# Fox attention: two alternating transposed-probability buffers and a re-staggered turn/exp/values schedule

A Trainium2 kernel in raw Bass, reviewed for correctness before it was run.

## The reference

~~~python
import jax, jax.numpy as jnp
from jax import lax
import numpy as np
D_MODEL = 1024
BATCH = 1
SEQ = 1024
DEPTH = 1
FOX_HEAD_DIM = 64
FOX_WIDTH = D_MODEL // 2
FOX_HEADS = FOX_WIDTH // FOX_HEAD_DIM
Q_BLOCK = 128
MLSTM_HEADS = 4
MLSTM_WIDTH = D_MODEL // 2
MLSTM_HEAD_DIM = MLSTM_WIDTH // MLSTM_HEADS
CONV_WIDTH = 4
CHUNK = 128
D_FF = -(-8 * D_MODEL // (3 * 256)) * 256
EPS = 1e-6
IN_SPLIT_SIZES = (
    FOX_WIDTH, FOX_WIDTH, FOX_WIDTH, FOX_HEADS,
    MLSTM_WIDTH, MLSTM_WIDTH, MLSTM_WIDTH, MLSTM_HEADS, MLSTM_HEADS,
    MLSTM_WIDTH,
    D_MODEL, D_MODEL,
)
IN_WIDTH = sum(IN_SPLIT_SIZES)
kernel_name = 'fox_mlstm_gated_hybrid_block'
def rms_norm(x, g):
    xf = x.astype(jnp.float32)
    y = xf * lax.rsqrt(jnp.mean(xf * xf, axis=-1, keepdims=True) + EPS)
    return (y * g.astype(jnp.float32)).astype(x.dtype)
def head_layer_norm(x, g):
    B, S, H, d = x.shape
    xf = x.astype(jnp.float32)
    mu = jnp.mean(xf, axis=-1, keepdims=True)
    xc = xf - mu
    y = xc * lax.rsqrt(jnp.mean(xc * xc, axis=-1, keepdims=True) + EPS)
    return y.reshape(B, S, H * d) * g.astype(jnp.float32)
def causal_conv_silu(u, w, b):
    S = u.shape[1]
    up = jnp.pad(u, ((0, 0), (CONV_WIDTH - 1, 0), (0, 0)))
    y = b + sum(w[j] * up[:, j:j + S] for j in range(CONV_WIDTH))
    return jax.nn.silu(y)
def fox_attention(q, k, v, logf):
    B, S, H, d = q.shape
    nb = S // Q_BLOCK
    scale = d ** -0.5
    c = jnp.cumsum(logf, axis=1).transpose(0, 2, 1)
    q_blocks = q.reshape(B, nb, Q_BLOCK, H, d).transpose(1, 0, 2, 3, 4)
    c_blocks = c.reshape(B, H, nb, Q_BLOCK).transpose(2, 0, 1, 3)
    k_pos = jnp.arange(S)
    def block(args):
        qi, ci, bi = args
        s = jnp.einsum('bqhd,bkhd->bhqk', qi, k).astype(jnp.float32) * scale
        s = s + ci[..., :, None] - c[:, :, None, :]
        q_pos = bi * Q_BLOCK + jnp.arange(Q_BLOCK)
        s = jnp.where(k_pos[None, :] <= q_pos[:, None], s, -jnp.inf)
        p = jax.nn.softmax(s, axis=-1).astype(v.dtype)
        return jnp.einsum('bhqk,bkhd->bqhd', p, v)
    out = lax.map(block, (q_blocks, c_blocks, jnp.arange(nb)))
    return out.transpose(1, 0, 2, 3, 4).reshape(B, S, H, d)
def mlstm_chunkwise(q, k, v, logi, logf):
    B, S, H, d = q.shape
    nc = S // CHUNK
    f32 = jnp.float32
    def to_chunks(t):
        return t.astype(f32).reshape(B, nc, CHUNK, H, -1).transpose(1, 0, 3, 2, 4)
    qc = to_chunks(q)
    kc = to_chunks(k) * (d ** -0.5)
    vc = to_chunks(v)
    ic = to_chunks(logi[..., None])[..., 0]
    fc = to_chunks(logf[..., None])[..., 0]
    causal = jnp.tril(jnp.ones((CHUNK, CHUNK), dtype=bool))
    def step(carry, inp):
        C, n, m = carry
        qi, ki, vi, li, lf = inp
        b = jnp.cumsum(lf, axis=-1)
        a = b + m[..., None]
        D = jnp.where(causal, b[..., :, None] - b[..., None, :] + li[..., None, :], -jnp.inf)
        m_t = jnp.maximum(a, jnp.max(D, axis=-1))
        w_inter = jnp.exp(a - m_t)
        w_intra = jnp.exp(D - m_t[..., None])
        s = jnp.einsum('bhtd,bhsd->bhts', qi, ki) * w_intra
        num = w_inter[..., None] * jnp.einsum('bhvk,bhtk->bhtv', C, qi) + jnp.einsum('bhts,bhsv->bhtv', s, vi)
        den = w_inter * jnp.einsum('bhk,bhtk->bht', n, qi) + jnp.sum(s, axis=-1)
        h = num / jnp.maximum(jnp.abs(den), jnp.exp(-m_t))[..., None]
        m_new = m_t[..., -1]
        w_state = jnp.exp(b[..., -1:] - b + li - m_new[..., None])
        decay = jnp.exp(b[..., -1] + m - m_new)
        C_new = decay[..., None, None] * C + jnp.einsum('bhs,bhsv,bhsk->bhvk', w_state, vi, ki)
        n_new = decay[..., None] * n + jnp.einsum('bhs,bhsk->bhk', w_state, ki)
        return (C_new, n_new, m_new), h
    init = (jnp.zeros((B, H, d, d), f32), jnp.zeros((B, H, d), f32), jnp.zeros((B, H), f32))
    _, h = lax.scan(step, init, (qc, kc, vc, ic, fc))
    return h.transpose(1, 0, 3, 2, 4).reshape(B, S, H, d)
def hybrid_mixer(x, g_mix, w_in, b_fox_f, g_q_fox, g_k_fox, conv_w, conv_b,
                 b_mlstm_i, b_mlstm_f, g_mlstm_h, w_fox_out, w_mlstm_out, w_o):
    B, S, _ = x.shape
    h = rms_norm(x, g_mix)
    proj = h @ w_in
    split_points = [int(p) for p in np.cumsum(IN_SPLIT_SIZES)[:-1]]
    (qa, ka, va, fa, qb, kb, vb, ib, fb, ob, ga, gb) = jnp.split(proj, split_points, axis=-1)
    qa = rms_norm(qa.reshape(B, S, FOX_HEADS, FOX_HEAD_DIM), g_q_fox)
    ka = rms_norm(ka.reshape(B, S, FOX_HEADS, FOX_HEAD_DIM), g_k_fox)
    va = va.reshape(B, S, FOX_HEADS, FOX_HEAD_DIM)
    logf_a = jax.nn.log_sigmoid((fa + b_fox_f).astype(jnp.float32))
    ya = fox_attention(qa, ka, va, logf_a).reshape(B, S, FOX_WIDTH)
    qkb = causal_conv_silu(jnp.concatenate([qb, kb], axis=-1), conv_w, conv_b)
    qb, kb = jnp.split(qkb, 2, axis=-1)
    qb = qb.reshape(B, S, MLSTM_HEADS, MLSTM_HEAD_DIM)
    kb = kb.reshape(B, S, MLSTM_HEADS, MLSTM_HEAD_DIM)
    vb = vb.reshape(B, S, MLSTM_HEADS, MLSTM_HEAD_DIM)
    logi_b = (ib + b_mlstm_i).astype(jnp.float32)
    logf_b = jax.nn.log_sigmoid((fb + b_mlstm_f).astype(jnp.float32))
    hb = mlstm_chunkwise(qb, kb, vb, logi_b, logf_b)
    yb = (head_layer_norm(hb, g_mlstm_h) * jax.nn.sigmoid(ob.astype(jnp.float32))).astype(x.dtype)
    merged = jax.nn.sigmoid(ga) * (ya @ w_fox_out) + jax.nn.sigmoid(gb) * (yb @ w_mlstm_out)
    return merged @ w_o
def swiglu_ffn(x, g_ffn, w_gate, w_up, w_down):
    h = rms_norm(x, g_ffn)
    return (jax.nn.silu(h @ w_gate) * (h @ w_up)) @ w_down
def setup_inputs(seed: int = 0) -> dict:
    key = jax.random.key(seed)
    ks = jax.random.split(key, 20)
    def nrm(k, shape, scale):
        return jax.random.normal(k, shape, jnp.float32) * scale
    return {
        'x': nrm(ks[0], (BATCH, SEQ, D_MODEL), 1.0),
        'g_mix': 1.0 + nrm(ks[1], (DEPTH, D_MODEL), 0.02),
        'w_in': nrm(ks[2], (DEPTH, D_MODEL, IN_WIDTH), D_MODEL ** -0.5),
        'b_fox_f': jnp.linspace(1.0, 4.0, FOX_HEADS)[None, :] + nrm(ks[3], (DEPTH, FOX_HEADS), 0.01),
        'g_q_fox': 1.0 + nrm(ks[4], (DEPTH, FOX_HEAD_DIM), 0.02),
        'g_k_fox': 1.0 + nrm(ks[5], (DEPTH, FOX_HEAD_DIM), 0.02),
        'conv_w': nrm(ks[6], (DEPTH, CONV_WIDTH, 2 * MLSTM_WIDTH), CONV_WIDTH ** -0.5),
        'conv_b': nrm(ks[7], (DEPTH, 2 * MLSTM_WIDTH), 0.01),
        'b_mlstm_i': nrm(ks[8], (DEPTH, MLSTM_HEADS), 0.1),
        'b_mlstm_f': jnp.linspace(3.0, 6.0, MLSTM_HEADS)[None, :] + nrm(ks[9], (DEPTH, MLSTM_HEADS), 0.01),
        'g_mlstm_h': 1.0 + nrm(ks[10], (DEPTH, MLSTM_WIDTH), 0.02),
        'w_fox_out': nrm(ks[11], (DEPTH, FOX_WIDTH, D_MODEL), FOX_WIDTH ** -0.5),
        'w_mlstm_out': nrm(ks[12], (DEPTH, MLSTM_WIDTH, D_MODEL), MLSTM_WIDTH ** -0.5),
        'w_o': nrm(ks[13], (DEPTH, D_MODEL, D_MODEL), D_MODEL ** -0.5),
        'g_ffn': 1.0 + nrm(ks[14], (DEPTH, D_MODEL), 0.02),
        'w_gate': nrm(ks[15], (DEPTH, D_MODEL, D_FF), D_MODEL ** -0.5),
        'w_up': nrm(ks[16], (DEPTH, D_MODEL, D_FF), D_MODEL ** -0.5),
        'w_down': nrm(ks[17], (DEPTH, D_FF, D_MODEL), D_FF ** -0.5),
    }
def reference(x, g_mix, w_in, b_fox_f, g_q_fox, g_k_fox, conv_w, conv_b, b_mlstm_i, b_mlstm_f,
              g_mlstm_h, w_fox_out, w_mlstm_out, w_o, g_ffn, w_gate, w_up, w_down):
    for l in range(DEPTH):
        x = x + hybrid_mixer(x, g_mix[l], w_in[l], b_fox_f[l], g_q_fox[l], g_k_fox[l], conv_w[l], conv_b[l],
                             b_mlstm_i[l], b_mlstm_f[l], g_mlstm_h[l], w_fox_out[l], w_mlstm_out[l], w_o[l])
        x = x + swiglu_ffn(x, g_ffn[l], w_gate[l], w_up[l], w_down[l])
    return x
_drawn_inputs = setup_inputs
def setup_inputs(seed=0):
    import zlib
    import numpy as np
    out = dict(_drawn_inputs(seed))
    spreads = {}
    factors = {'g_mix': 3.843,
     'g_q_fox': 8.0,
     'g_k_fox': 8.0,
     'conv_b': 64.0,
     'b_mlstm_i': 64.0,
     'g_mlstm_h': 8.0,
     'g_ffn': 4.064}
    for name, (base, spread) in spreads.items():
        noise = np.random.default_rng([zlib.crc32(name.encode()), seed]).standard_normal(out[name].shape)
        drawn = base * np.exp(spread * noise) if base else spread * noise
        out[name] = __import__('jax').numpy.asarray(drawn.astype(out[name].dtype))
    for name, factor in factors.items():
        out[name] = (out[name] * factor).astype(out[name].dtype)
    return out
~~~

## The kernel before

This version passed the check below.

Parts that the change does not touch are left out, as marked.

~~~python
from contextlib import ExitStack
import numpy as np
import concourse.bass as bass
from concourse import mybir
F32 = mybir.dt.float32
F32R = mybir.dt.float32r
BF16 = mybir.dt.bfloat16
ACT = mybir.ActivationFunctionType
ALU = mybir.AluOpType
AX_X = mybir.AxisListType.X
P = 128
SEQ = 1024
D_MODEL = 1024
KT = D_MODEL // P
TT = SEQ // P
HALF = SEQ // 2
FOX_HEADS, FOX_DIM = 8, 64
FOX_WIDTH = FOX_HEADS * FOX_DIM
PAIRS = FOX_HEADS // 2
ML_HEADS, ML_DIM = 4, 128
ML_WIDTH = ML_HEADS * ML_DIM
CHUNK = 128
CHUNKS = SEQ // CHUNK
TAPS = 4
D_FF = 2816
FT = D_FF // P
EPS = 1e-6
MASKED = -1e30
LOWEST = -3e38
COL = {}
# ... lines 31 to 36 left out
IN_WIDTH = _at
ROW_FA, ROW_IB, ROW_FB = 0, 32, 64
GATE_ROWS = ROW_FB + ML_HEADS
RING = 3
U_GATES = 0
U_VALUES = 1
U_FOX = U_VALUES + 8
FOX_UNITS = 6
U_ML = U_FOX + PAIRS * FOX_UNITS
ML_UNITS = 3
ML_STEPS = CHUNKS // 2
U_MERGE = U_ML + ML_STEPS * ML_UNITS
U_FFN = U_MERGE + 2 * KT
U_END = U_FFN + 3 * FT
assert U_FOX % RING == 0 and FOX_UNITS % RING == 0 and ML_UNITS % RING == 0 and U_MERGE % RING == 0
G_IN_FOX = PAIRS
N_TAPS_COLS = TAPS + 1
N_CONST = 13
def raw_count(n, rounds):
    return n // RING + (1 if n % RING else 0) + rounds
def ml_stores(q, j):
    before = 4 + 2 * PAIRS
    return before + 2 * q + (j == 2) if j % 2 == 0 else before + q
TURN_GAP, VALUES_GAP = 3, 6
ATTEND_AFTER = 20
def fox_schedule():
    def half(j, h):
        return ([("unit", j)] if h == 0 else []) + [("dense", j, h, a, a + 1) for a in range(24)] + [("half", j, h)]
    def then(j, h, x, xh):
        steps = half(j, h)
        return steps[:7] + [("norm", x, xh)] + steps[7:] + [("parts", x, xh)]
    head = half(0, 0) + then(0, 1, 0, 0) + then(1, 0, 0, 1) + then(1, 1, 1, 0) + then(2, 0, 1, 1)
    rest = half(2, 1) + [e for j in (3, 4, 5) for h in (0, 1) for e in half(j, h)]
    steps = 2 * TT
    attend, gap = [[("scores", 0), ("exp", 0), ("scores", 1), ("exp", 1)]], [0]
    for s in range(steps):
        group = [("turn", s, 0)]
        if s + 2 < steps:
            group.append(("scores", s + 2))
        if s // 2 >= 4:
            if s + 2 >= steps:
                attend.append(group)
                gap.append(TURN_GAP)
                group = []
            group.append(("turn", s, 1))
        if s + 2 < steps:
            group.append(("exp", s + 2))
        attend += [group, [("values", s)]]
        gap += [TURN_GAP, VALUES_GAP if s // 2 >= 4 else TURN_GAP + 1]
    n_mm = sum(e[0] == "dense" for e in rest)
    out, seen, used, later = [], 0, 0, []
    for e in rest:
        if e[0] == "dense":
            while used < len(attend) and sum(gap[:used + 1]) * (n_mm - ATTEND_AFTER) <= (seen - ATTEND_AFTER) * sum(gap):
                out += attend[used]
                used += 1
            while later and seen >= later[0][0]:
                out.append(later.pop(0)[1])
            seen += 1
        out.append(e)
        if e[0] == "half" and e[1] in (2, 3) and e[2] == 1:
            later += [(seen + 5 * n, ("conv", e[1], n)) for n in range(TAPS)] + [(seen + 21, ("silu", e[1]))]
    assert not later
    return head + out + [x for a in attend[used:] for x in a]
def ml_schedule():
    steps = [("kq", 0), ("num", 0), ("state", 0), ("kq", 1), ("out", 0), ("num", 1), ("flip", 0), ("state", 1),
             ("out", 1), ("flip", 1)]
    at = [0, 18, 34, 54, 58, 74, 84, 90, 104, 138]
    out, seen = [], 0
    for j in range(ML_UNITS):
        for h in (0, 1):
            if h == 0:
                out.append(("unit", j))
            for a in range(24):
                while at and at[0] <= seen:
                    out.append(steps.pop(0))
                    at.pop(0)
                out.append(("dense", j, h, a, a + 1))
                seen += 1
            out.append(("half", j, h))
    return out + steps
def turn_fill(s, part):
    i = s // 2
    return (s if i < 4 else 8 + 2 * (s - 8)) + part
FILLS = turn_fill(2 * TT - 1, 1) + 1
ML_STEP_COUNT = {"kq": 5, "num": 7, "state": 4, "out": 7, "flip": 1}
ML_SETUP = 3
ML_OFFSET = {}
ML_V_STEPS = 0
# ... lines 126 to 129 left out
Y_BANKS = (4, 5, 7, 6, 2, 3, 4, 5)
X_START = 16
DOWN_START = 16
def ml_at(q, kind, c, steps):
    return ML_SETUP + ML_V_STEPS * q + ML_OFFSET[kind, c] + steps
def hybrid_block(nc, x, g_mix, w_in, b_fox_f, g_q_fox, g_k_fox, conv_w, conv_b, b_mlstm_i, b_mlstm_f,
                 g_mlstm_h, w_fox_out, w_mlstm_out, w_o, g_ffn, w_gate, w_up, w_down, out):
# ... lines 137 to 139 left out
    d_qk = nc.dram_tensor("d_qk", (2 * ML_HEADS, P, SEQ), F32, kind="Internal").ap()
    d_v = nc.dram_tensor("d_v", (TT, P, ML_WIDTH), F32, kind="Internal").ap()
    d_ob = nc.dram_tensor("d_ob", (ML_HEADS, P, SEQ), F32, kind="Internal").ap()
    d_g = nc.dram_tensor("d_g", (2 * KT, P, SEQ), F32, kind="Internal").ap()
    d_c = nc.dram_tensor("d_c", (4, FOX_HEADS, SEQ), F32R, kind="Internal").ap()
    d_m = nc.dram_tensor("d_m", (2, ML_HEADS, SEQ), F32, kind="Internal").ap()
# ... lines 146 to 149 left out
    with ExitStack() as ctx:
        def sb(name, shape, dt=F32, where=ctx):
            return where.enter_context(nc.sbuf_tensor(name, shape, dt))
        def sem(name):
            return ctx.enter_context(nc.semaphore(name))
# ... lines 155 to 177 left out
        def chunk_buffers(n, where):
            return (sb(f"qc{n}", [P, ML_HEADS, CHUNK], where=where), sb(f"kc{n}", [P, ML_HEADS, CHUNK], where=where),
                    sb(f"vc{n}", [P, ML_HEADS, ML_DIM + 1], where=where),
                    sb(f"m_rows{n}", [P, 2, ML_HEADS, CHUNK], where=where),
                    sb(f"oc{n}", [P, ML_HEADS, CHUNK], where=where))
        with ExitStack() as early:
            X0 = sb("X0", [P, TT, D_MODEL], where=early)
            scale0 = sb("scale0", [P, TT, P], where=early)
            dump0 = sb("dump0", [P, 4, D_MODEL], where=early)
        with ExitStack() as gates:
            V = sb("V", [P, TT, FOX_WIDTH], where=gates)
# ... lines 189 to 192 left out
            csum = sb("csum", [GATE_ROWS, SEQ], where=gates)
            negs = sb("negs", [GATE_ROWS, SEQ], where=gates)
            u_m = sb("u_m", [GATE_ROWS, 2, SEQ], where=gates)
            shift = sb("shift", [GATE_ROWS, SEQ], where=gates)
            wi_em = sb("wi_em", [GATE_ROWS, 2, SEQ], where=gates)
            m_prev = sb("m_prev", [GATE_ROWS, CHUNKS], where=gates)
        with ExitStack() as mid:
            sb("fox_V", [P, TT, FOX_WIDTH], where=mid)
            QHL = sb("QHL", [P, 2, SEQ], F32R, where=mid)
            KHH = sb("KHH", [P, 2, SEQ], F32R, where=mid)
            Y = sb("Y", [P, TT, FOX_WIDTH], where=mid)
            QHC = sb("QHC", [P, 2, SEQ], F32R, where=mid)
            KLC = sb("KLC", [P, 2, SEQ], F32R, where=mid)
        with ExitStack() as mlo:
            sb("ml_before_", [P, 6, 2 * SEQ], where=mlo)
            YB = sb("YB", [P, ML_HEADS, SEQ], where=mlo)
        with ExitStack() as mlp:
            chunk1 = chunk_buffers(1, mlp)
            state = sb("state", [P, ML_HEADS, ML_DIM + 1], where=mlp)
            HN = sb("HN", [P, ML_WIDTH], where=mlp)
        with ExitStack() as late:
            X = sb("X", [P, TT, D_MODEL], where=late)
            scale = sb("scale", [P, TT, P], where=late)
            dump = sb("dump", [P, 4, D_MODEL], where=late)
        big = ctx.enter_context(nc.sbuf_tensor("big_region", [P, 2 * TT * D_MODEL], F32))
        with ExitStack() as fox:
            stage = sb("stage", [P, 2, SEQ], where=fox)
            sq = sb("sq", [P, HALF], where=fox)
            root = sb("root", [P, HALF], where=fox)
            prob = sb("prob", [P, 2, SEQ], where=fox)
            probT = sb("probT", [P, TT, P], where=fox)
            qk_raw = sb("qk_raw", [P, 2, SEQ], where=fox)
            conv_in = sb("conv_in", [P, TAPS - 1 + SEQ], where=fox)
            conv_acc = sb("conv_acc", [P, SEQ], where=fox)
        with ExitStack() as gates2:
            sb("gates_before_", [P, 3, SEQ], where=gates2)
            c_parts = sb("c_parts", [FOX_HEADS, 4, SEQ], F32R, where=gates2)
        with ExitStack() as mlt:
            sb("ml_stage_", [P, 2, SEQ], where=mlt)
            decay = sb("decay", [P, ML_HEADS, CHUNK], where=mlt)
            qs = sb("qs", [P, ML_HEADS, CHUNK], where=mlt)
            sw = sb("sw", [P, ML_HEADS, CHUNK], where=mlt)
            kw = sb("kw", [P, ML_HEADS, ML_DIM], where=mlt)
            hb = sb("hb", [P, ML_HEADS, ML_DIM], where=mlt)
            hsq = sb("hsq", [P, ML_HEADS, ML_DIM], where=mlt)
            sb("ml_probT_", [P, TT, P], where=mlt)
            chunk0 = chunk_buffers(0, mlt)
        with ExitStack() as fin:
            A_hi = sb("A_hi", [P, 3, SEQ], F32R, where=fin)
            A_lo = sb("A_lo", [P, 3, SEQ], F32R, where=fin)
            sg = sb("sg", [P, 2, SEQ], where=fin)
        qc, kc, vc, m_rows, oc = zip(chunk0, chunk1)
        PS = ctx.enter_context(nc.psum_tensor("PS", [P, 8, HALF], F32))
        def score_row(s):
            bank = 2 + 2 * (s % 2)
            return PS[:, bank:bank + 2, :].rearrange("p b n -> p (b n)")[:, 0:(s // 2 + 1) * P]
        x_in = [sem(f"x_in{t}") for t in range(TT)]
        gains_in = sem("gains_in")
        const_in = sem("const_in")
        table_in = sem("table_in")
        const_set = sem("const_set")
        cols_set = sem("cols_set")
        gate_zero = sem("gate_zero")
        gate_raw = sem("gate_raw")
        w_raw = [sem(f"w_raw{s}") for s in range(RING)]
        w_first = sem("w_first")
        w_hi = sem("w_hi")
        w_lo = sem("w_lo")
        w_used = sem("w_used")
# ... lines 262 to 290 left out
        probT_set = [sem("probT_set0"), sem("probT_set1")]
        y_mm = sem("y_mm")
        rinv_set = sem("rinv_set")
        y_set = sem("y_set")
# ... lines 295 to 329 left out
        def _(pe):
# ... lines 331 to 398 left out
            with pe.Fori(0, PAIRS) as p:
                for step in fox_steps:
# ... lines 401 to 411 left out
                    elif kind == "norm":
# ... lines 413 to 415 left out
                        pe.matmul(PS[:, 2 + 2 * q_or_k + h, :], head_mean[:], sq[:], start=True,
                                  stop=True).then_inc(mean_mm, 1)
                    elif kind == "scores":
                        s, = at
                        i, hd = divmod(s, 2)
# ... lines 421 to 426 left out
                        if s >= 2:
                            pe.wait_ge(prob_set, 2 * TT * p + s - 1)
                        rows = slice(0, (FOX_DIM + 4, P)[hd])
                        passes = ((QHL[:, hd, i * P:(i + 1) * P], KHH[:, hd, :]),
                                  (QHC[rows, hd, i * P:(i + 1) * P], KLC[rows, hd, :]))
                        bank = 2 + 2 * (s % 2)
                        for part in range(0, length, HALF):
                            n = min(HALF, length - part)
                            diagonal = part + n == length
                            dst = PS[:, bank + part // HALF, 0:n]
                            for first, (query, key) in zip((True, False), passes):
                                last = pe.matmul(dst, query, key[:, part:part + n], start=first,
                                                 stop=not (first or diagonal))
                            if diagonal:
                                last = pe.matmul(PS[:, bank + part // HALF, n - P:n], ident_bf[:], mask_bf[:],
                                                 start=False, stop=True)
                        last.then_inc(score_mm, 1)
                    elif kind == "turn":
                        s, part = at
                        if part == 0:
                            pe.wait_ge(prob_set, 2 * TT * p + s + 1)
                        if part:
                            pe.wait_ge(probT_set[0], 2 * TT * p + s + 1)
                        elif s > 8:
                            pe.wait_ge(probT_set[1], TT * p + s - 8)
                        elif s:
                            pe.wait_ge(probT_set[0], 2 * TT * p + s)
                        for b in range(4 * part, min(4 * part + 4, s // 2 + 1)):
                            last = pe.transpose(PS[:, 6, (b % 4) * P:(b % 4 + 1) * P],
                                                prob[:, s % 2, b * P:(b + 1) * P], ident[:])
                        last.then_inc(prob_turn, 1)
                    elif kind == "values":
                        s, = at
                        i, hd = divmod(s, 2)
                        pe.wait_ge(probT_set[0], 2 * TT * p + s + 1)
                        if i >= 4:
                            pe.wait_ge(probT_set[1], TT * p + s - 7)
                        if s:
                            pe.wait_ge(y_set, 2 * TT * p + s)
                        for b in range(i + 1):
                            head = bass.ds(p * P + hd * FOX_DIM, FOX_DIM)
                            last = pe.matmul(PS[:, 7, 0:FOX_DIM], probT[:, b, :], V[:, b, head],
                                             start=b == 0, stop=b == i)
                        last.then_inc(y_mm, 1)
            pe.wait_ge(ml_v, ML_SETUP)
            with pe.Fori(0, ML_STEPS) as q:
                for step in ml_steps:
                    kind, *at = step
                    if kind == "unit":
                        j, = at
                        pe.wait_ge(w_lo, U_ML + ML_UNITS * q + j + 1)
                    elif kind == "dense":
                        j, h, a, b = at
                        done = 2 * FOX_UNITS * PAIRS + 2 * ML_UNITS * q + 2 * j + h
                        if a == 0:
                            pe.wait_ge(tile_out, done + 1)
                        last = dense(h, j % RING, h, a, b)
                        if b == 24:
                            last.then_inc(tile_mm, 1)
                    elif kind == "kq":
                        c, = at
                        if c == 0:
                            pe.wait_ge(ml_v, ML_SETUP + ML_V_STEPS * q)
                        for which in (0, 1):
                            pe.wait_ge(chunk_in[which][c], 16 * (q + 1))
                        for h in range(ML_HEADS):
                            pe.transpose(PS[:, 6, h * P:(h + 1) * P], kc[c][:, h, :], ident[:])
                        for h in range(ML_HEADS):
                            last = pe.matmul(PS[:, 2, h * P:(h + 1) * P], kc[c][:, h, :], qc[c][:, h, :],
                                             start=True, stop=True)
                        last.then_inc(kq_mm, 1)
                    elif kind == "num":
                        c, = at
                        pe.wait_ge(chunk_in[2][c], 16 * (q + 1))
                        pe.wait_ge(ml_v, ml_at(q, "kq", c, 4))
                        for h in range(ML_HEADS):
# ... lines 503 to 575 left out
            pe.sem_inc(down_mm, DOWN_START)
            with pe.Fori(0, 2) as r:
                for i in range(3):
                    n = U_MERGE + 2 * i + 1
# ... lines 580 to 613 left out
            for h in range(2):
                dense(2 + h, (U_FFN + 1) % RING, h, 0, 24).then_inc(gu_mm, 1)
            with pe.Fori(0, FT // 2 - 1) as r:
                for i in range(2):
                    n = U_FFN + 3 * i + 2
# ... lines 619 to 626 left out
        def _(act):
# ... lines 628 to 691 left out
            with act.Fori(0, PAIRS) as p:
                for step in fox_steps:
# ... lines 694 to 698 left out
                    elif kind == "half":
# ... lines 700 to 708 left out
                        elif j < 4:
# ... lines 710 to 712 left out
                            act.activation(conv_in[:, TAPS - 1 + h * HALF:TAPS - 1 + (h + 1) * HALF],
                                           PS[:, h, :], ACT.Copy).then_inc(tile_out, 1)
                        else:
                            if h == 0:
                                act.wait_ge(stored[j % 2], 16 * (4 + 2 * p + 1))
                            act.wait_ge(tile_mm, n + 3)
                            act.activation(stage[:, j % 2, tokens], PS[:, h, :], ACT.Tanh,
                                           scale=0.5).then_inc(tile_out, 1)
                    elif kind == "norm":
                        x_, h = at
                        if x_ or h:
                            act.wait_ge(qk_norm, 4 * p + 2 * x_ + h)
                        act.wait_ge(mean_mm, 4 * p + 2 * x_ + h + 1)
                        act.activation(root[:], PS[:, 2 + 2 * x_ + h, :], ACT.Sqrt,
                                       bias=eps_col[:]).then_inc(root_set, 1)
                    elif kind == "parts":
                        x_, h = at
                        tokens = slice(h * HALF, (h + 1) * HALF)
                        act.wait_ge(qk_norm, 4 * p + 2 * x_ + h + 1)
                        upper, lower = slice(0, FOX_DIM), slice(FOX_DIM, P)
                        for dst, to, frm in ((QHL, upper, upper), (QHL, lower, lower), (QHC, upper, upper),
                                             (QHC, lower, lower)) if x_ == 0 else \
                                            ((KHH, upper, upper), (KHH, lower, lower), (KHH, lower, upper),
                                             (KHH, upper, lower)):
                            act.activation(dst[to, int(frm is lower), tokens], qk_raw[frm, x_, tokens],
                                           ACT.Copy).then_inc(qk_hi, 1)
                    elif kind == "silu":
                        j, = at
                        act.wait_ge(stored[j % 2], 16 * (4 + 2 * p))
                        act.wait_ge(conv_step, 4 * (2 * p + j - 2) + 4)
                        act.activation(stage[:, j % 2, :], conv_acc[:], ACT.Tanh, scale=0.5).then_inc(tanh_set, 1)
                    elif kind == "turn" and at[1] == 0:
                        s = at[0]
                        n = min(4, s // 2 + 1)
                        if s:
                            act.wait_ge(y_mm, 2 * TT * p + s)
                        act.wait_ge(prob_turn, FILLS * p + turn_fill(s, 0) + 1)
                        act.activation(probT[:, 0:n, :].rearrange("p b q -> p (b q)"), PS[:, 6, 0:n * P],
                                       ACT.Copy).then_inc(probT_set[0], 1)
                    elif kind == "exp":
                        s, = at
                        length = (s // 2 + 1) * P
                        if s >= 2:
                            act.wait_ge(prob_turn, FILLS * p + turn_fill(s - 2, int((s - 2) // 2 >= 4)) + 1)
                            act.wait_ge(rinv_set, 2 * TT * p + s - 1)
                        act.wait_ge(nmax_set, 2 * TT * p + s + 1)
                        act.activation(prob[:, s % 2, 0:length], score_row(s), ACT.Exp, bias=nmax[:, s % 2:s % 2 + 1],
                                       accum_out=psumrow[:, s % 2:s % 2 + 1]).then_inc(prob_set, 1)
            with act.Fori(0, ML_STEPS) as q:
                for step in ml_steps:
                    kind, *at = step
                    if kind == "unit":
                        j, = at
                        act.wait_ge(tile_mm, 2 + 2 * FOX_UNITS * PAIRS + 2 * ML_UNITS * q + 2 * j)
                        split(U_ML + j + 2, ML_UNITS // RING * q)
                    elif kind == "half":
                        j, h = at
                        n = 2 * FOX_UNITS * PAIRS + 2 * ML_UNITS * q + 2 * j + h
                        if h == 0:
                            act.wait_ge(stored[j % 2], 16 * ml_stores(q, j))
                        act.wait_ge(tile_mm, n + 3)
                        act.activation(stage[:, j % 2, h * HALF:(h + 1) * HALF], PS[:, h, :], ACT.Tanh,
                                       scale=0.5).then_inc(tile_out, 1)
                    elif kind == "kq":
                        c, = at
                        act.wait_ge(ml_v, ml_at(q, "kq", c, 2))
                        act.activation(decay[:], decay[:], ACT.Exp).then_inc(decay_set, 1)
                    elif kind == "out":
                        c, = at
                        act.wait_ge(ml_v, ml_at(q, "out", c, 5))
                        act.activation(hstat[:, 4, :], hstat[:, 3, :], ACT.Sqrt, bias=eps_col[:],
                                       scale=1.0 / ML_DIM).then_inc(ml_root, 1)
            for b in range(2):
                for h in range(2):
                    for i in range(4):
                        n = 4 * h + i
                        if b == 0:
                            act.wait_ge(turned, 2 * KT + n + 1)
                            src = PS[:, Y_BANKS[n], :]
                        else:
                            src = YB[:, i, h * HALF:(h + 1) * HALF]
                        act.activation(actT_hi[:, 4 * b + i, h * HALF:(h + 1) * HALF], src,
# ... lines 795 to 806 left out
            merge_hi(0, 0, 1)
            with act.Fori(0, 2) as r:
                for i in range(3):
                    m = 3 * r + i + 1
# ... lines 811 to 845 left out
            def ffn_tile(m, n, rounds, a_slot):
# ... lines 847 to 854 left out
                for h in range(2):
                    glu_hi(m, h, a_slot)
            with act.Fori(0, FT // 2 - 1) as r:
                for i in range(2):
                    at = 3 * i + 2
# ... lines 860 to 863 left out
        def _(dve):
# ... lines 865 to 887 left out
            for hd in range(2):
                at = slice(hd * FOX_DIM, (hd + 1) * FOX_DIM)
                dve.memset(head_mean[at, at], 1.0 / FOX_DIM).then_inc(cols_set, 1)
            dve.wait_ge(const_set, 8)
            scale_diagonals(0, 0, scale0)
# ... lines 893 to 895 left out
            dve.wait_ge(const_in, 16 * N_CONST)
            dve.tensor_scalar(g_qk[:, 0:1], g_qk[:, 0:1], FOX_DIM ** -0.5, None, ALU.mult).then_inc(cols_set, 1)
            dve.tensor_scalar(g_ml[:], g_ml[:], 0.5, None, ALU.mult).then_inc(cols_set, 1)
            ml = slice(ROW_FB, ROW_FB + ML_HEADS)
# ... lines 900 to 947 left out
            for i, rows_of in enumerate((QHC, KLC)):
                whole = rows_of[:].bitcast(F32)
                dve.memset(whole[FOX_DIM:FOX_DIM + 4, 0, :], 1.0).then_inc(ones_set, 1)
                dve.memset(whole[0:FOX_DIM, 1, :], 0.0).then_inc(ones_set, 1)
                dve.wait_ge(ones_set, 3 * i + 2)
                dve.memset(whole[0:4, 1, :], 1.0).then_inc(ones_set, 1)
            with dve.Fori(0, PAIRS) as p:
                for step in fox_steps:
# ... lines 956 to 959 left out
                    elif kind == "half":
# ... lines 961 to 965 left out
                        if j == 4:
                            dve.tensor_scalar(stage[:, j % 2, :], stage[:, j % 2, :], 1.0, g_ml[:, bass.ds(p, 1)],
                                              ALU.add, ALU.mult).then_inc(tile_set, 1)
                        else:
                            dve.tensor_scalar(stage[:, j % 2, :], stage[:, j % 2, :], 0.5, 0.5, ALU.mult,
                                              ALU.add).then_inc(tile_set, 1)
                    elif kind == "conv":
# ... lines 973 to 975 left out
                        if n == 0:
                            dve.wait_ge(tile_out, 2 * FOX_UNITS * p + 2 * j + 4)
                            dve.tensor_scalar(conv_acc[:], conv_in[:, tap:tap + SEQ], taps[:, tile, tap].opt(),
                                              taps[:, tile, TAPS].opt(), ALU.mult, ALU.add).then_inc(conv_step, 1)
                        else:
                            dve.wait_ge(conv_step, 4 * (2 * p + j - 2) + n)
                            dve.scalar_tensor_tensor(conv_acc[:], conv_in[:, tap:tap + SEQ],
# ... lines 983 to 992 left out
                    elif kind == "parts":
                        x_, h = at
                        tokens = slice(h * HALF, (h + 1) * HALF)
                        for hd in range(2):
                            rows = slice(hd * FOX_DIM, (hd + 1) * FOX_DIM)
                            other = slice((1 - hd) * FOX_DIM, (2 - hd) * FOX_DIM)
                            hi = (QHL, KHH)[x_][rows, hd, tokens].bitcast(F32)
                            dst = KLC[rows, hd, tokens] if x_ else QHL[other, hd, tokens]
                            dve.wait_ge(qk_hi, 16 * p + 8 * x_ + 4 * h + hd + 1)
                            dve.tensor_tensor(dst, qk_raw[rows, x_, tokens], hi,
                                              ALU.subtract).then_inc(qk_set, 1)
                    elif kind == "silu":
                        j, = at
                        n = 2 * p + j - 2
                        dve.wait_ge(tanh_set, n + 1)
                        dve.scalar_tensor_tensor(stage[:, j % 2, :], stage[:, j % 2, :], 1.0, conv_acc[:], ALU.add,
                                                 ALU.mult).then_inc(conv_mul, 1)
                        dve.wait_ge(conv_mul, n + 1)
                        dve.tensor_scalar(stage[:, j % 2, :], stage[:, j % 2, :],
                                          0.5 if j == 2 else 0.5 * ML_DIM ** -0.5, None,
                                          ALU.mult).then_inc(tile_set, 1)
                    elif kind == "scores":
                        s, = at
                        dve.wait_ge(score_mm, 2 * TT * p + s + 2)
                        dve.tensor_reduce(nmax[:, s % 2:s % 2 + 1], score_row(s), AX_X, ALU.max,
                                          negate=True).then_inc(nmax_set, 1)
                    elif kind == "turn":
                        s, part = at
                        n = s // 2 + 1 - 4
                        if part == 0:
                            dve.wait_ge(prob_set, 2 * TT * p + s + 1)
                            dve.reciprocal(rinv[:, s % 2:s % 2 + 1],
                                           psumrow[:, s % 2:s % 2 + 1]).then_inc(rinv_set, 1)
                        else:
                            dve.wait_ge(y_mm, 2 * TT * p + s)
                            dve.wait_ge(prob_turn, FILLS * p + turn_fill(s, 1) + 1)
                            dve.tensor_copy(probT[:, 4:4 + n, :].rearrange("p b q -> p (b q)"),
                                            PS[:, 6, 0:n * P]).then_inc(probT_set[1], 1)
                    elif kind == "values":
                        s, = at
                        i, hd = divmod(s, 2)
                        n = 2 * TT * p + s
                        dve.wait_ge(rinv_set, n + 1)
                        dve.wait_ge(y_mm, n + 1)
                        dve.tensor_scalar(Y[:, i, bass.ds(p * P + hd * FOX_DIM, FOX_DIM)], PS[:, 7, 0:FOX_DIM],
                                          rinv[:, hd:hd + 1], None, ALU.mult).then_inc(y_set, 1)
            for c in range(2):
                dve.memset(vc[c][:, :, ML_DIM:ML_DIM + 1], 1.0).then_inc(ml_v, 1)
            dve.memset(state[:].rearrange("p h n -> p (h n)"), 0.0).then_inc(ml_v, 1)
            with dve.Fori(0, ML_STEPS) as q:
                for step in ml_steps:
                    kind, *at = step
                    if kind == "unit":
                        j, = at
                        split(U_ML + j + 2, ML_UNITS // RING * q)
                        continue
                    if kind == "half":
                        j, h = at
                        if h:
                            dve.wait_ge(tile_out, 2 * FOX_UNITS * PAIRS + 2 * ML_UNITS * q + 2 * j + h + 3)
                            dve.tensor_scalar(stage[:, j % 2, :], stage[:, j % 2, :], 0.5, 0.5, ALU.mult,
                                              ALU.add).then_inc(tile_set, 1)
                        continue
                    if kind == "dense":
                        continue
                    c, = at
                    chunk = bass.ds(2 * q + c, 1)
                    def step_done(n, kind=kind, c=c):
                        dve.wait_ge(ml_v, ml_at(q, kind, c, n))
                    def by_head(cols):
                        return cols.unsqueeze(2).to_broadcast([P, ML_HEADS, CHUNK])
# ... lines 1064 to 1131 left out
            def piece_lo(b, h, i):
                n = 4 * h + i
                tokens = slice(h * HALF, (h + 1) * HALF)
                src = YB[:, i, tokens] if b else PS[:, Y_BANKS[n], :]
                dve.wait_ge(act_hi, 2 * KT + 8 * b + n + 1)
                dve.tensor_tensor(actT_lo[:, 4 * b + i, tokens], src, actT_hi[:, 4 * b + i, tokens].bitcast(F32),
# ... lines 1138 to 1187 left out
            for t in range(TT):
                dve.wait_ge(x_in[t], 32)
            with dve.Fori(0, 2) as r:
                for i in range(3):
                    merge_tile(3 * r + i + 1, U_MERGE + 2 * i + 1, 2 * r, (i + 1) % 3)
# ... lines 1193 to 1218 left out
            def ffn_tile(m, n, rounds, a_slot):
# ... lines 1220 to 1230 left out
                a_lo_part(KT + m, 1, a_slot, 1)
            with dve.Fori(0, FT // 2 - 1) as r:
                for i in range(2):
                    at = 3 * i + 2
# ... lines 1235 to 1239 left out
        def _(sp):
# ... lines 1241 to 1252 left out
            for b, name in enumerate(("va", "vb")):
                for u in range(4):
# ... lines 1255 to 1258 left out
                    sp.dma_start(W_raw[:, n % RING, :].rearrange("p (k n) -> p k n", k=2),
                                 src.rearrange("(k p) n -> p k n", p=P)).then_inc(w_raw[n % RING], 16)
            with sp.Fori(0, PAIRS) as p:
                for j, name in enumerate(("qa", "ka", "qb", "kb", "ob", "ga")):
                    load(U_FOX + FOX_UNITS * p + j, j % RING, w_cols(w_in, P * p + COL[name]))
            with sp.Fori(0, ML_STEPS) as q:
                for j in range(ML_UNITS):
                    col = COL["ga"] + P * G_IN_FOX + P * ML_UNITS * q + P * j
# ... lines 1267 to 1282 left out
            for t in range(TT):
                sp.dma_start(X[:, t, :], x_tiles[t]).then_inc(x_in[t], 16)
            with sp.Fori(0, 2) as r:
                for i in range(3):
                    n = U_MERGE + 6 * r + 2 * i + 3
# ... lines 1288 to 1291 left out
            load(U_FFN + 1, (U_FFN + 1) % RING, w_cols(w_up, 0))
            with sp.Fori(0, FT // 2 - 1) as r:
                for i in range(2):
                    n = U_FFN + 6 * r + 3 * i + 2
# ... lines 1296 to 1310 left out
        def _(pool):
# ... lines 1312 to 1332 left out
            consts = (
                [(gate_bias[row:row + n, :], b[0].rearrange("(p a) -> p a", a=1))
                 for row, b, n in ((ROW_FA, b_fox_f, FOX_HEADS), (ROW_IB, b_mlstm_i, ML_HEADS),
                                   (ROW_FB, b_mlstm_f, ML_HEADS))]
                + [(g_qk[hd * FOX_DIM:(hd + 1) * FOX_DIM, i:i + 1], g[0].rearrange("(p a) -> p a", a=1))
                   for i, g in enumerate((g_q_fox, g_k_fox)) for hd in range(2)]
                + [(g_ml[:], g_mlstm_h[0].rearrange("(k p) -> p k", p=P))]
# ... lines 1340 to 1366 left out
            def load_c(p):
                wait(score_mm, 2 * TT * p + 1)
                for hd, q_row in enumerate((FOX_DIM, 0)):
                    for i, rows_of in enumerate((QHC, KLC)):
                        rows = slice(q_row + 2 * i, q_row + 2 * i + 2)
                        pool.dma_start(rows_of[rows, hd:hd + 1, :],
                                       d_c[2 * i:2 * i + 2, bass.ds(2 * p + hd, 1), :]).then_inc(c_in[i], 16)
            def store_tile(p, n):
                wait(tile_set, 4 * p + n + 1)
                store(one((d_qk, d_qk, d_ob, d_g)[n], p + ML_HEADS if n == 1 else p), n % 2)
            def load_chunk(n, c):
                tok = bass.ds(CHUNK * n, CHUNK)
# ... lines 1379 to 1387 left out
            def load_o(n, c):
                pool.dma_start(oc[c][:], d_ob[:, :, bass.ds(CHUNK * n, CHUNK)].rearrange("h p t -> p h t"))\
                    .then_inc(chunk_in[5][c], 16)
            with pool.Fori(0, PAIRS - 1) as p:
                load_c(p)
                for n in range(4):
# ... lines 1394 to 1427 left out
            def load_g(m):
                for i in range(2):
                    pool.dma_start(sg[:, i, :], one(d_g, m + KT * i)).then_inc(g_in[i], 16)
            with pool.Fori(0, ML_STEPS - 1) as q:
                ml_stage(q, True)
            ml_stage(ML_STEPS - 1, False)
            pool.wait_ge(stored[0], 16 * ml_stores(ML_STEPS, 0))
            pool.wait_ge(stored[1], 16 * ml_stores(ML_STEPS, 1))
            with pool.Fori(1, KT) as m:
                wait(a_lo, 2 * m)
                load_g(m)
            split(U_FFN)
            split(U_FFN + 1)
_INS = ["x", "g_mix", "w_in", "b_fox_f", "g_q_fox", "g_k_fox", "conv_w", "conv_b", "b_mlstm_i", "b_mlstm_f",
        "g_mlstm_h", "w_fox_out", "w_mlstm_out", "w_o", "g_ffn", "w_gate", "w_up", "w_down"]
def kernel(**inputs):
# ... lines 1444 to 1447 left out
    for name in _INS:
        a = np.ascontiguousarray(inputs[name])
        arrays[f"in_{name}"] = a
        args.append(nc.dram_tensor(f"in_{name}", a.shape, F32, kind="ExternalInput").ap())
    out = nc.dram_tensor("out", (1, SEQ, D_MODEL), F32, kind="ExternalOutput").ap()
# ... lines 1453 to 1456 left out
~~~

## The change

The change gives the transposed probabilities two buffers, chosen by the parity of the step, so that the value matmuls of step s-1 can run while step s is being transposed and evacuated. The second buffer, `probT_odd`, takes no new SBUF: it is laid over `sq` and `root`, which only the q/k normalisation at the head of each trip uses. `fox_schedule` now emits `values` one step late, after the next step's transposes and exponentials. The waits on `y_mm` in ScalarE and VectorE are loosened by one step to match.

~~~diff
--- before.py
+++ after.py
@@ -68,22 +68,16 @@
     head = half(0, 0) + then(0, 1, 0, 0) + then(1, 0, 0, 1) + then(1, 1, 1, 0) + then(2, 0, 1, 1)
     rest = half(2, 1) + [e for j in (3, 4, 5) for h in (0, 1) for e in half(j, h)]
     steps = 2 * TT
     attend, gap = [[("scores", 0), ("exp", 0), ("scores", 1), ("exp", 1)]], [0]
-    for s in range(steps):
-        group = [("turn", s, 0)]
-        if s + 2 < steps:
-            group.append(("scores", s + 2))
-        if s // 2 >= 4:
-            if s + 2 >= steps:
-                attend.append(group)
-                gap.append(TURN_GAP)
-                group = []
-            group.append(("turn", s, 1))
-        if s + 2 < steps:
-            group.append(("exp", s + 2))
-        attend += [group, [("values", s)]]
-        gap += [TURN_GAP, VALUES_GAP if s // 2 >= 4 else TURN_GAP + 1]
+    for s in range(steps + 1):
+        if s < steps:
+            attend.append([("turn", s, 0)] + ([("scores", s + 2)] if s + 2 < steps else []))
+            gap.append(TURN_GAP)
+        group = ([("turn", s, 1)] if 4 <= s // 2 < TT else []) + ([("exp", s + 2)] if s + 2 < steps else []) \
+            + ([("values", s - 1)] if s else [])
+        attend.append(group)
+        gap.append(VALUES_GAP if s // 2 >= 4 else TURN_GAP)
     n_mm = sum(e[0] == "dense" for e in rest)
     out, seen, used, later = [], 0, 0, []
     for e in rest:
         if e[0] == "dense":
@@ -223,8 +217,12 @@
             probT = sb("probT", [P, TT, P], where=fox)
             qk_raw = sb("qk_raw", [P, 2, SEQ], where=fox)
             conv_in = sb("conv_in", [P, TAPS - 1 + SEQ], where=fox)
             conv_acc = sb("conv_acc", [P, SEQ], where=fox)
+        with ExitStack() as fox2:
+            sb("fox_before_", [P, 2, SEQ], where=fox2)
+            probT_odd = sb("probT_odd", [P, TT, P], where=fox2)
+        probT = (probT, probT_odd)
         with ExitStack() as gates2:
             sb("gates_before_", [P, 3, SEQ], where=gates2)
             c_parts = sb("c_parts", [FOX_HEADS, 4, SEQ], F32R, where=gates2)
         with ExitStack() as mlt:
@@ -464,9 +462,9 @@
                         if s:
                             pe.wait_ge(y_set, 2 * TT * p + s)
                         for b in range(i + 1):
                             head = bass.ds(p * P + hd * FOX_DIM, FOX_DIM)
-                            last = pe.matmul(PS[:, 7, 0:FOX_DIM], probT[:, b, :], V[:, b, head],
+                            last = pe.matmul(PS[:, 7, 0:FOX_DIM], probT[s % 2][:, b, :], V[:, b, head],
                                              start=b == 0, stop=b == i)
                         last.then_inc(y_mm, 1)
             pe.wait_ge(ml_v, ML_SETUP)
             with pe.Fori(0, ML_STEPS) as q:
@@ -743,12 +741,12 @@
                         act.activation(stage[:, j % 2, :], conv_acc[:], ACT.Tanh, scale=0.5).then_inc(tanh_set, 1)
                     elif kind == "turn" and at[1] == 0:
                         s = at[0]
                         n = min(4, s // 2 + 1)
-                        if s:
-                            act.wait_ge(y_mm, 2 * TT * p + s)
+                        if s >= 2:
+                            act.wait_ge(y_mm, 2 * TT * p + s - 1)
                         act.wait_ge(prob_turn, FILLS * p + turn_fill(s, 0) + 1)
-                        act.activation(probT[:, 0:n, :].rearrange("p b q -> p (b q)"), PS[:, 6, 0:n * P],
+                        act.activation(probT[s % 2][:, 0:n, :].rearrange("p b q -> p (b q)"), PS[:, 6, 0:n * P],
                                        ACT.Copy).then_inc(probT_set[0], 1)
                     elif kind == "exp":
                         s, = at
                         length = (s // 2 + 1) * P
@@ -1023,11 +1021,11 @@
                             dve.wait_ge(prob_set, 2 * TT * p + s + 1)
                             dve.reciprocal(rinv[:, s % 2:s % 2 + 1],
                                            psumrow[:, s % 2:s % 2 + 1]).then_inc(rinv_set, 1)
                         else:
-                            dve.wait_ge(y_mm, 2 * TT * p + s)
+                            dve.wait_ge(y_mm, 2 * TT * p + s - 1)
                             dve.wait_ge(prob_turn, FILLS * p + turn_fill(s, 1) + 1)
-                            dve.tensor_copy(probT[:, 4:4 + n, :].rearrange("p b q -> p (b q)"),
+                            dve.tensor_copy(probT[s % 2][:, 4:4 + n, :].rearrange("p b q -> p (b q)"),
                                             PS[:, 6, 0:n * P]).then_inc(probT_set[1], 1)
                     elif kind == "values":
                         s, = at
                         i, hd = divmod(s, 2)
~~~

## The check

The check is the build for the chip, then a run in the instruction-level simulator with its race detector on. The run must end, and the outputs must be finite and agree with the reference within bounds. The ways it can end:

A. it passes
B. a data race: two accesses to the same memory (SBUF, PSUM or DRAM) that nothing orders, a PSUM bank conflict among them
C. a semaphore race: a wait that different increments can meet, or an increment or clear that is not ordered with a wait and can change what the wait sees
D. deadlock or hang: instructions wait on each other for ever, whether the build finds the cycle, the simulator stops, or the run times out
E. NaN or inf turns up in an output or on the way
F. wrong values: finite, but they differ from the reference by more than the check allows
G. a read of memory that was never written or still holds another tile's data, or an access out of bounds
H. the build refuses the kernel: no space, an operand or instruction that the hardware rules do not allow, or a check of the builder such as low-precision accumulation
I. the chip stops the program with an error

## The review, before the run

**Placement of `probT_odd` (in floats from the start of `fox`).** `stage` is 0–2048, `sq` 2048–2560, `root` 2560–3072, `prob` 3072–5120 and `probT` 5120–6144. `fox_before_` is 2048 long, so `probT_odd` is 2048–3072, exactly `sq` plus `root`. Blocks 0–3, written by ScalarE, cover `sq`. Blocks 4–7, written by VectorE, cover `root`. No space is added, and the names are new.

**Aliasing within a trip.** The last norm is (1,1), and its parts come before `rest`. The first odd write, `turn(1,0)`, follows the chain norm, `qk_norm`, parts, `scores`, `nmax_set`, exp, `prob_turn`. ScalarE itself has already waited on `mean_mm` for the last read of `sq`. VectorE's first write into the `root` area is at s=9, far behind its own norm. Safe.

**Aliasing across trips.** `values(15)` reads `probT_odd` last. The next trip's `sq` depends on that trip's first dense tile, which TensorE issues after `values(15)`. Matmuls complete in program order (the Trainium skill, "TensorE: Matmul & The Clock Gate"), so `tile_mm` covers the read. The write to `root` follows `mean_mm`, which is later still. The body that writes `sq` is not shown, but any writer needs the new tile first.

**Aliasing after the loop.** `decay` is 2048–2560 and `qs` 2560–3072, now over `probT_odd`. VectorE fills them after its own `values(15)`, which waits `dve.wait_ge(y_mm, n + 1)`. `chunk0` starts at 6144 and is not touched.

**Reuse of the buffers.** ScalarE at step s waits `y_mm` ≥ 16p+s-1, so values 0..s-2 are done, and s-2 is the last reader of `probT[s % 2]`. VectorE's part 1 uses the same count. Steps 0 and 1 of a trip have no `y_mm` wait, but `prob_turn` of the new trip comes after the old `values(15)` on TensorE.

**Schedule.** For s=9 the list is turn(9,0), scores 11, turn(9,1), exp 11, values 8. The tail is turn(15,0), then turn(15,1) with values 14, then values 15 from the extra s=16 pass. Each of the 16 steps appears once in every kind, and turn part 1 appears for s=8..15, so `FILLS` and the per-trip counts are unchanged. `attend` and `gap` both have 34 entries.

**Deadlock.** Every wait names an entry earlier in the shared list, or the producing side of the same entry:
- Turn(s,1) needs ScalarE's copy of turn(s,0), which needs values s-2, issued before turn(s,0).
- Turn(s,0) for s>8 needs VectorE's copy of s-1, which needs values s-3.
- Exp(s+2) needs turn(s,1), placed just before it, and the reciprocal of s.
- Values(s-1) needs `y_set` of s-2.

**PSUM.** Bank 6 is refilled only after `probT_set[0]` or `probT_set[1]` reports the previous evacuation. Bank 7 is rewritten only after `y_set`. Score banks still wait for `prob_set` of s-2.

**Statistics.** `psumrow` and `nmax` keep their old guards. `rinv[s%2]` is rewritten at turn(s,0), after `values(s-2)` and with `values(s-1)` using the other column. The values are right.

**Least trusted place.** Before the change, `values(s-1)` lay between them, and its `y_mm` wait covered `y_set` of s-2. Now the only wait between them in the attention steps is on `prob_set`, which proves nothing about `values(s-2)`.

This is a write after a read on one in-order engine. The hazard the Trainium skill measures ("VectorE: DVE Perf Modes") is a read after a write. A later instruction's write should not overtake an earlier instruction's scalar read. The open point is whether the race detector demands a semaphore here as well.

**Numerics.** The operations and accumulation order are the same. Only blocks 0..i, all written, are read.

Chances: A 0.77, B 0.13, C 0.01, D 0.03, E 0.01, F 0.02, G 0.01, H 0.02, I 0.00.

Forecast: A

## The result

The version failed with a data race.

~~~text
RaceCondition: Single-core race (core 0)
WRITE(rinv) without proper synchronization with prior op READ(rinv) which is DVE instruction #97, but this WRITE is only synchronized with DVE instructions through #93.
Prior Instruction I-4539 : DVE TensorScalarPtr out=[dt.float32@Y_set:R[DVE_tmp_4537][[4096, 128], [1, 64]]] in=[dt.float32@PS_set+3584:[[4096, 128], [1, 64]], dt.float32@rinv_set:[[2, 128], [1, 1]]] op0=AluOpType.mult reverse0=False op1=AluOpType.bypass reverse1=False apply_transpose=False is_tensor_scalar_addr=False is_scalar_tensor_tensor=False is_tensor_tensor_scan=False negate_second_output=False  update:S[y_set]++1
Current Instruction I-4541 : DVE Reciprocal wait:S[prob_set]>=R[DVE_tmp_4471] out=[dt.float32@rinv_set:[[2, 128], [1, 1]]] in=[dt.float32@psumrow_set:[[2, 128], [1, 1]]]  update:S[rinv_set]++1
~~~

## The repair

A later version passed the same check. Against the failing version:

~~~diff
--- before.py
+++ after.py
@@ -51,19 +51,19 @@
 assert U_FOX % RING == 0 and FOX_UNITS % RING == 0 and ML_UNITS % RING == 0 and U_MERGE % RING == 0
 G_IN_FOX = PAIRS
 N_TAPS_COLS = TAPS + 1
 N_CONST = 13
 def raw_count(n, rounds):
     return n // RING + (1 if n % RING else 0) + rounds
 def ml_stores(q, j):
     before = 4 + 2 * PAIRS
     return before + 2 * q + (j == 2) if j % 2 == 0 else before + q
-TURN_GAP, VALUES_GAP = 3, 6
+TURN_GAP, VALUES_GAP = 3, 4
 ATTEND_AFTER = 20
 def fox_schedule():
     def half(j, h):
         return ([("unit", j)] if h == 0 else []) + [("dense", j, h, a, a + 1) for a in range(24)] + [("half", j, h)]
     def then(j, h, x, xh):
         steps = half(j, h)
         return steps[:7] + [("norm", x, xh)] + steps[7:] + [("parts", x, xh)]
     head = half(0, 0) + then(0, 1, 0, 0) + then(1, 0, 0, 1) + then(1, 1, 1, 0) + then(2, 0, 1, 1)
     rest = half(2, 1) + [e for j in (3, 4, 5) for h in (0, 1) for e in half(j, h)]
@@ -1012,18 +1012,20 @@
                     elif kind == "scores":
                         s, = at
                         dve.wait_ge(score_mm, 2 * TT * p + s + 2)
                         dve.tensor_reduce(nmax[:, s % 2:s % 2 + 1], score_row(s), AX_X, ALU.max,
                                           negate=True).then_inc(nmax_set, 1)
                     elif kind == "turn":
                         s, part = at
                         n = s // 2 + 1 - 4
                         if part == 0:
+                            if s >= 2:
+                                dve.wait_ge(y_set, 2 * TT * p + s - 1)
                             dve.wait_ge(prob_set, 2 * TT * p + s + 1)
                             dve.reciprocal(rinv[:, s % 2:s % 2 + 1],
                                            psumrow[:, s % 2:s % 2 + 1]).then_inc(rinv_set, 1)
                         else:
                             dve.wait_ge(y_mm, 2 * TT * p + s - 1)
                             dve.wait_ge(prob_turn, FILLS * p + turn_fill(s, 1) + 1)
                             dve.tensor_copy(probT[s % 2][:, 4:4 + n, :].rearrange("p b q -> p (b q)"),
                                             PS[:, 6, 0:n * P]).then_inc(probT_set[1], 1)
                     elif kind == "values":
~~~

## Which parts matter

Each of these was run through the same check:

- only the part of the repair at lines 60 to 60 (from `TURN_GAP, VALUES_GAP = 3, 6`) of the failing version: failed with a data race, as before
- only the part of the repair at lines 1021 to 1021 (from `dve.wait_ge(prob_set, 2 * TT * p + s + 1)`) of the failing version: passed the check

## Why

**The fault.** `rinv` has one column per step parity. VectorE's `values` step reads a column as a scalar in `rinv[:, hd:hd + 1]`. Two steps later, `dve.reciprocal(rinv[:, s % 2:s % 2 + 1],` overwrites it. The only wait on that write is `dve.wait_ge(prob_set, 2 * TT * p + s + 1)`.

**What ordered the pair before.** With the score reductions left out, VectorE's attention order was values(s-2), turn(s-1), values(s-1), turn(s,0).
- VectorE's values(s-1) waited `dve.wait_ge(y_mm, n + 1)`.
- TensorE's values(s-1) had first waited `pe.wait_ge(y_set, 2 * TT * p + s)`, with its own step for `s`. That count is 16p+s-1 here, so it includes values(s-2).
- VectorE therefore learned that its own read was complete before it reached the reciprocal.

**What the change removed.** `[("values", s - 1)]` is now emitted one step late. The attention order on VectorE becomes values(s-2), turn(s,0). The operation that carried the ordering, values(s-1), now follows the write.

**What the remaining waits prove.**
- `prob_set` at 16p+s+1 means exp(s) is done. Exp(s) waited for `nmax_set` of s, and VectorE issues scores(s) before values(s-2).
- Values(s-2) itself waited for `y_mm`. TensorE's matmul for that step had waited for `y_set` at most as far as values(s-3).
- Neither chain reaches values(s-2).

This matches the message. The read is DVE instruction #97, the write is ordered only "through #93", and its listed wait is `S[prob_set]`. The read is a multiply of `PS_set+3584`, and 3584 is 7 × 512, so it is bank 7, the values output. Both `rinv_set` operands print without an offset, which is column 0, so the step is even.

**The repair.** The lines that matter are `if s >= 2:` and `dve.wait_ge(y_set, 2 * TT * p + s - 1)`. By the end of values(s-2) in trip p, `y_set` has had 16p + (s-1) increments, so the wait names exactly that read. The increment sits on the reading instruction itself and comes earlier on the same engine, so this wait cannot deadlock.

Run alone, these lines passed. They establish a real completion order and do not merely hide the report.

Steps 0 and 1 need no such wait. Exp(0) and exp(1) of a new trip wait for `nmax_set` from VectorE reductions issued after the previous trip's values(15). This is a reading of the code, consistent with the pass.

`VALUES_GAP` going from 6 to 4 only changes how attention steps are spread among the dense matmuls. Alone it failed with a data race as before, so it has nothing to do with the cure.

**What is not settled.** The evidence does not show which VectorE instruction is #93, nor which even step or trip is reported. Other VectorE work is interleaved, and part of it is not shown. The version with only the wait passed, so no other part of the change, the overlay of `probT_odd` on `sq` and `root` included, fails this check.

## On a chip

Nothing shown settles whether a chip would go wrong here. The Trainium skill's "VectorE: DVE Perf Modes" measures stale data for a same-engine read after a write and describes a pipeline drain between operations that it says is not a data-visibility fence, while this is a write after a read on an in-order engine and no page measures that case. If the write did overtake the scalar read, a block of `Y` would be scaled by the wrong row sum.

## The review in hindsight

The review found the right pair and the right mechanism. It says that values(s-1) used to lie between the read and the write, and that the remaining wait on `prob_set` "proves nothing about `values(s-2)`". It still forecast A, with B at 0.13.

The step that went wrong is resting the forecast on "A later instruction's write should not overtake an earlier instruction's scalar read." That answers a question about the chip, but the check includes a race detector. The next sentence leaves open "whether the race detector demands a semaphore here as well", and the forecast then takes the favourable side without evidence.

The code gave a hint. VectorE waits on its own earlier memset with `dve.wait_ge(ones_set, 3 * i + 2)` before it overwrites part of the same rows. That is a write after a write on one engine, where queue order alone would seem enough. It does not prove the rule for a write after a read, but it shows that the passing kernel did not lean on queue order there. With no chain of waits from the read to the write, B deserved the larger share.

The overlay, count, schedule and deadlock checks are not contradicted by any run.

## What to carry to other kernels

When a schedule change moves an operation later, list the orderings its waits gave to other pairs, including pairs on its own engine. For each small reused buffer, such as a per-row scalar column, find a chain of semaphore waits from the last read to the next write. This check reported a write after a read on one engine although that engine runs its queue in order, so program order alone did not close this pair for the check. A wait on the reader's own completion count, placed before the write, was enough here.
